# A change to a kernel

A Trainium2 kernel in Tile. Each change is traced through the code before it is run; then its result is given, and at the end why.

## The inputs

From the reference program:

~~~python
D_MODEL = 1024
BATCH = 1
SEQ = 256
DEPTH = 2
DEC_BATCH = 8
DEC_SEQ = 1
PAST_LEN = 256
PAGE_SIZE = 128
HEAD_DIM = 64
D_SB = D_MODEL // 2
D_RWKV = D_MODEL // 2
N_HEADS_SB = D_SB // HEAD_DIM
N_HEADS_RWKV = D_RWKV // HEAD_DIM
RANK_DECAY = D_MODEL // 16
RANK_ICLR = D_MODEL // 16
RANK_GATE = D_MODEL // 8
SB_COLS = 3 * D_SB
RWKV_SPLITS = [D_RWKV, 2 * D_RWKV, 3 * D_RWKV, 3 * D_RWKV + RANK_DECAY, 3 * D_RWKV + RANK_DECAY + RANK_ICLR]
RWKV_COLS = 3 * D_RWKV + RANK_DECAY + RANK_ICLR + RANK_GATE
IN_COLS = SB_COLS + RWKV_COLS
Q_BLOCK = 128
SB_BIAS_LO = -7.0
SB_BIAS_HI = -4.0
S5_GROUP = 16
S5_GROUPS = D_MODEL // S5_GROUP
S5_STATE = 64
D_FF = ((8 * D_MODEL // 3 + 127) // 128) * 128
N_EVEN = (DEPTH + 1) // 2
N_ODD = DEPTH // 2
DN_ALPHA = (2.0 * DEPTH) ** 0.25
DN_BETA = (8.0 * DEPTH) ** -0.25
LN_EPS = 1e-5
GN_EPS = 64e-5
kernel_name = 'hybrid_sb_rwkv7_s5_macaron_deepnorm_step'
_first_inputs = setup_inputs
_narrow_inputs = setup_inputs
~~~

The reference program's inputs, by name, type and shape:

~~~text
x_prompt: float32 [1, 256, 1024]
x_sample: float32 [8, 1, 1024]
cache_k_sb: float32 [1, 20, 128, 8, 64]
cache_v_sb: float32 [1, 20, 128, 8, 64]
page_table: int32 [8, 2]
state_wkv: float32 [1, 8, 8, 64, 64]
state_shift: float32 [1, 8, 1792]
state_s5: float32 [1, 8, 64, 64, 2]
ln_g: float32 [2, 3, 1024]
ln_b: float32 [2, 3, 1024]
ffn1_wg: float32 [2, 1024, 2816]
ffn1_wu: float32 [2, 1024, 2816]
ffn1_wd: float32 [2, 2816, 1024]
ffn2_wg: float32 [2, 1024, 2816]
ffn2_wu: float32 [2, 1024, 2816]
ffn2_wd: float32 [2, 2816, 1024]
w_in_even: float32 [1, 1024, 3328]
w_out_even: float32 [1, 1024, 1024]
sb_bias: float32 [1, 8]
mu_shift: float32 [1, 1792]
w0: float32 [1, 512]
w_w2: float32 [1, 64, 512]
a0: float32 [1, 512]
w_a2: float32 [1, 64, 512]
w_g2: float32 [1, 128, 512]
k_k: float32 [1, 512]
k_a: float32 [1, 512]
r_k: float32 [1, 8, 64]
gn_g: float32 [1, 512]
gn_b: float32 [1, 512]
lam_re: float32 [1, 64, 64]
lam_im: float32 [1, 64, 64]
log_dt: float32 [1, 64]
b_re: float32 [1, 64, 64, 16]
b_im: float32 [1, 64, 64, 16]
c_re: float32 [1, 64, 16, 64]
c_im: float32 [1, 64, 16, 64]
d_skip: float32 [1, 1024]
w_glu_out: float32 [1, 1024, 1024]
w_glu_gate: float32 [1, 1024, 1024]
~~~

## The kernel

This version passes the check below. Parts that the changes do not touch are left out, as marked.

~~~python
import math
from contextlib import ExitStack, contextmanager
import numpy as np
import concourse.bass as bass
import concourse.tile as tile
from concourse import mybir
F32 = mybir.dt.float32
F32R = mybir.dt.float32r
BF16 = mybir.dt.bfloat16
I32 = mybir.dt.int32
AF = mybir.ActivationFunctionType
ALU = mybir.AluOpType
AX = mybir.AxisListType
PSUM = bass.MemoryType.PSUM
DRAM = bass.MemoryType.DRAM
NP = 256
NB = 8
NT = NP + NB
NO = NT + 2
D = 1024
KD = 8
KF = 22
ALPHA = 4.0 ** 0.25
LN_EPS = 1e-5
GN_EPS = 64e-5
NEG = -1e30
EXP_LN = 6
PIO2 = (1.5703125, 0.00048375129699707031, 7.549789948768648e-08)
LN2 = (0.693359375, -2.12194440e-4)
BPC = 8
G1 = 3
# ... lines 32 to 39 stand in the diff
NVEC = 138
BURST = 4
C_ONES = 0
C_BONE = 128
C_GRAM = 256
C_ID = 384
C_TRI = 512
C_SEL = 640
C_ALL = 768
C_LVL = 896
C_SCAN = 1280
C_HEAD = C_SCAN + NT
C_DM = C_HEAD + 8
C_CEN = C_DM + 64
NCST = C_CEN + 128
def constants():
    c = np.zeros((128, NCST), np.float32)
    p = np.arange(128)[:, None]
    f = np.arange(128)[None, :]
    c[:, C_ONES:C_ONES + 128] = 1.0 / D
    c[:, C_BONE:C_BONE + 128] = (p // 64 == f // 64)
    t = f % 64
    c[:, C_GRAM:C_GRAM + 128] = np.where(f < 64, t > p % 64, t >= p % 64)
    c[:, C_ID:C_ID + 128] = (p == f)
    c[:, C_TRI:C_TRI + 128] = -1.0 * (p >= f)
    half, b, h = p // 64, (p // 8) % 8, p % 8
    g, m, bb = f // 32, (f % 32) // 8, f % 8
    c[:, C_SEL:C_SEL + 128] = (g % 2 == half) & (b == bb) & (h == 2 * m + g // 2)
    c[:, C_ALL:C_ALL + 128] = -1.0
    for i in range(6):
        w = 2 ** i
        t = np.arange(64)[None, :]
        s = p % 64
        c[:, C_LVL + 64 * i:C_LVL + 64 * i + 64] = ((t // w) % 2 == 1) & (s // w == t // w - 1)
    c[:, C_SCAN:C_SCAN + NT] = 1.0
    c[:, C_SCAN:C_SCAN + NP:64] = 0.0
    c[:, C_SCAN + NP:C_SCAN + NT] = 0.0
    c[:, C_HEAD:C_HEAD + 8] = (p % 32 == np.arange(8)[None, :])
    f = np.arange(64)[None, :]
    c[:, C_DM:C_DM + 64] = (p % 64 == f)
    f = np.arange(128)[None, :]
    c[:, C_CEN:C_CEN + 128] = (p == f) - (p // 64 == f // 64) / 64.0
    return c
def select():
    p, i, g = np.arange(128)[:, None, None], np.arange(4)[None, :, None], np.arange(32)[None, None, :]
    return (p == 4 * g + i).astype(np.float32)
def gu(layer, f, first):
    o = []
    if first:
        for k in range(KD):
            for m in range(G1):
                o += [(f + "_wg", layer, k, m), (f + "_wu", layer, k, m)]
    for m in range(G1 if first else 0, KF):
        o += [(f + "_wg", layer, k, m) for k in range(KD)]
        o += [(f + "_wu", layer, k, m) for k in range(KD)]
    o += [(f + "_wd", layer, k, m) for m in range(KD) for k in range(KF)]
# ... lines 96 to 102 stand in the diff
GG = 2
def odd_order():
    def glu(k, ms):
        return [(w, 0, k, m) for m in ms for w in ("w_glu_out", "w_glu_gate")]
    o = []
    for k in range(KD - 1):
        o += glu(k, range(GG))
    for k in range(KD - 1):
        o += glu(k, [GG])
    for k in range(KD - 1, KD):
        o += glu(k, range(GG + 1))
    for m in range(GG + 1, KD):
        o += [("w_glu_out", 0, k, m) for k in range(KD)]
        o += [("w_glu_gate", 0, k, m) for k in range(KD)]
    return o
def weight_order():
    return (gu(0, "ffn1", True) + even_order() + gu(0, "ffn2", True)
            + gu(1, "ffn1", True) + odd_order() + gu(1, "ffn2", True))
def chunks(n):
    at, sizes = [0], [2, 4] + [2 * G1] * (KD - 1)
    while at[-1] < n:
        at.append(min(n, at[-1] + (sizes.pop(0) if sizes else BPC)))
    return at
SPLIT = 3
BANKS = dict(A=2, B=3, C=1, D=2)
class Stream:
    def __init__(self, tc, dram, order, raw_p, w_p, ahead):
        self.tc, self.nc, self.dram, self.order = tc, tc.nc, dram, order
        self.raw_p, self.w_p, self.ahead = raw_p, w_p, ahead
        self.at = chunks(len(order))
        self.n = len(self.at) - 1
        self.cur = 0
        self.next_load = 0
        self.next_split = 0
        self.pos = 0
        self.tiles, self.raws = {}, []
        self.hold = False
        self.after = None
    def load(self, c):
        nc = self.nc
        w = (self.at[c + 1] - self.at[c]) * 128
        raw = self.raw_p.tile([128, BPC * 128], F32, tag="raw", name="raw")
        with ExitStack() as e:
            if self.after:
                e.enter_context(self.tc.issue_after(self.after.ins))
            nc.sync.dma_start(out=raw[:, :w], in_=self.dram[c, :, :w])
        self.raws.append(raw)
    def split(self, c):
        nc = self.nc
        raw = self.raws.pop(0)
        w = (self.at[c + 1] - self.at[c]) * 128
        wh = self.w_p.tile([128, BPC * 128], F32R, tag="wh", name="wh")
        wl = self.w_p.tile([128, BPC * 128], F32R, tag="wl", name="wl")
        nc.scalar.copy(wh[:, :w], raw[:, :w])
        nc.vector.tensor_tensor(out=wl[:, :w], in0=raw[:, :w], in1=wh[:, :w], op=ALU.subtract)
        self.tiles[c] = (wh, wl)
    def take(self, key):
        assert self.order[self.pos] == key, (self.order[self.pos], key)
        if self.pos == self.at[self.cur + 1]:
            self.cur += 1
        c, b = self.cur, self.pos - self.at[self.cur]
        while self.next_load < min(c + 1 + self.ahead, self.n):
            self.load(self.next_load)
            self.next_load += 1
        while self.next_split < min(c + 1 + SPLIT * (not self.hold), self.n):
            self.split(self.next_split)
            self.next_split += 1
        self.pos += 1
        if b == 0:
            self.tiles.pop(c - 1, None)
        wh, wl = self.tiles[c]
        return wh[:, b * 128:(b + 1) * 128], wl[:, b * 128:(b + 1) * 128]
class Trunk:
    def __init__(self, ctx, tc, a, order):
        self.tc, self.nc, self.a = tc, tc.nc, a
        nc = self.nc
        def pool(n, b, **k):
            return ctx.enter_context(tc.tile_pool(name=n, bufs=b, **k))
        self.const = pool("const", 1)
        self.xp = pool("xp", 1)
# ... lines 183 to 185 left out
        self.ws = Stream(tc, a["w"], order, pool("raw", 3), pool("w", 4), 3)
# ... lines 187 to 217 left out
    def banks(self, **groups):
        self.groups = {tag: list(g) for tag, g in groups.items()}
    def ps(self, shape, name, tag="mm"):
        g = self.groups[tag].pop(0)
        self.groups[tag].append(g)
        t = self.psum.tile([128, 512], F32, tag=g, name=name, bufs=BANKS[g])
        n = int(np.prod(shape[1:]))
        t = t[:shape[0], :n]
        if len(shape) == 3:
            t = t.rearrange("p (a b) -> p a b", b=shape[2])
        elif len(shape) == 4:
            t = t.rearrange("p (a b c) -> p a b c", b=shape[2], c=shape[3])
        return t
    def block(self, ps, key, xh, xl, start, stop, full=False):
        wh, wl = self.ws.take(key)
        mm = self.nc.tensor.matmul
# ... lines 234 to 236 left out
        mm(ps, lhsT=wh, rhs=xh, start=start, stop=False)
        mm(ps, lhsT=wh, rhs=xl, start=False, stop=False)
# ... lines 239 to 245 left out
    def advance(self):
        with self.tc.issue_after(self.last_v.ins):
            next(self.side, None)
    def new_r(self, ln, raw=True, tmp=None, pool=False):
        nc = self.nc
        self.r = self.xp.tile([128, KD, NT], F32, tag="r", name="r")
        self.raw = raw
        self.dk = tmp or (lambda: self.sp.tile([128, NT], F32, tag="h", name="dk"))
        self.add = (nc.gpsimd if pool else nc.vector).tensor_tensor
        if raw:
            self.rh = self.xp.tile([128, KD, NO], F32R, tag="rh", name="rh")
            self.rl = self.xp.tile([128, KD, NO], F32R, tag="rl", name="rl")
            s = slice(ln * 16, ln * 16 + 16)
            nc.gpsimd.tensor_copy(self.rh[:, :, NT:NO], self.gbh[:, s].rearrange("p (k t) -> p k t", t=2))
            nc.gpsimd.tensor_copy(self.rl[:, :, NT:NO], self.gbl[:, s].rearrange("p (k t) -> p k t", t=2))
        self.acc = self.sp.tile([128, NT], F32, tag="acc", name="acc", bufs=1)
        self.sq = self.sp.tile([128, NT], F32, tag="sq", name="sq", bufs=1)
    def put_r(self, ln, m, ps, base=None):
        nc = self.nc
        mm = nc.tensor.matmul
# ... lines 266 to 273 left out
        if self.raw:
            last = [nc.scalar.activation(self.rh[:, m, :NT], r, AF.Copy, scale=self.g(ln, m))]
# ... lines 276 to 279 left out
        if m == H - 1:
            mu = self.ps([128, NT], "mu", "ms")
            mm(mu, lhsT=self.ones, rhs=self.acc, start=True, stop=True)
            self.nmu = self.xp.tile([128, NT], F32, tag="mu", name="nmu")
            nc.scalar.activation(self.nmu, mu, AF.Copy, scale=-float(KD // H))
            nc.vector.scalar_tensor_tensor(out=self.acc, in0=self.nmu, scalar=float(H), in1=self.acc, op0=ALU.mult, op1=ALU.add)
        for k in () if m < H - 1 else range(H) if m < H else [m]:
# ... lines 287 to 289 left out
            last = [nc.scalar.activation(t, d, AF.Square)]
# ... lines 291 to 300 left out
        if self.raw:
            self.last_v = nc.vector.scalar_tensor_tensor(out=self.rl[:, m, :NT], in0=r, scalar=self.g(ln, m),
                                                         in1=self.rh[:, m, :NT], op0=ALU.mult, op1=ALU.subtract)
# ... lines 304 to 307 left out
    def stats(self):
# ... lines 309 to 311 left out
        nc.scalar.activation(d2, self.dl, AF.Square)
        self.rstd = self.xp.tile([128, NT], F32, tag="rstd", name="rstd")
        self.last_v = tt(out=self.rstd, in0=self.var, in1=d2, op=ALU.subtract)
        nc.scalar.activation(self.rstd, self.rstd, AF.Sqrt, bias=self.eps[:, 0:1])
# ... lines 316 to 324 left out
    def norm_block(self, ln, k, split=True):
        nc = self.nc
        nc.scalar.activation(self.xn[:, k, :], self.unit(k), AF.Identity, scale=self.g(ln, k), bias=self.b(ln, k))
# ... lines 328 to 337 left out
    def new_x(self, split=True):
        self.xn = self.xp.tile([128, KD, NT], F32, tag="xn", name="xn")
        if split:
            self.new_h()
    def new_h(self):
        self.xh = self.xp.tile([128, KD, NT], F32R, tag="xh", name="xh")
        self.xl = self.xp.tile([128, KD, NT], F32R, tag="xl", name="xl")
# ... lines 345 to 352 left out
    def ffn(self, layer, f, ln_in, ln_out, raw=True):
        nc = self.nc
        with ExitStack() as ctx:
# ... lines 356 to 361 left out
            ps = [self.ps([128, NO if raw_in else NT], f"raw{i}") for i in range(2 * G1)]
            xh, xl = (self.rh, self.rl) if raw_in else (self.xh, self.xl)
            for k in range(KD):
                if not raw_in:
                    self.split_block(k)
                for m in range(G1):
                    for i, w in enumerate(("_wg", "_wu")):
# ... lines 369 to 383 left out
            else:
                self.new_x()
                done = 0
                for m in range(G1):
# ... lines 388 to 390 left out
                    nc.scalar.activation(sg, tg, AF.Silu, bias=bg)
                    h = self.sp.tile([128, NT], F32, tag="h", name="h")
                    nc.vector.scalar_tensor_tensor(out=h, in0=tu, scalar=bu, in1=sg, op0=ALU.add, op1=ALU.mult)
                    nc.scalar.activation(hh[:, m, :], h, AF.Copy, scale=0.5)
# ... lines 395 to 410 left out
            self.new_r(ln_out, raw)
            for m in range(KD):
# ... lines 413 to 417 left out
                    self.advance()
                self.ws.hold = m == KD - 2
                if first and m == KD - 2:
                    for _ in self.side:
                        pass
            self.stats()
    def even(self, ln_in, ln_out):
        with ExitStack() as ctx:
            self.rw = ctx.enter_context(self.tc.tile_pool(name="rw", bufs=1))
            self._even(ctx, ln_in, ln_out)
    def tw(self, shape, name, bufs=None, tag=None, dt=F32):
        return self.rw.tile(shape, dt, tag=tag or name, name=name, bufs=bufs)
    def slot(self, shape, name, dt=F32):
        return self.rw.tile(shape, dt, tag="slot", name=name, bufs=11)
    def page(self, shape, name):
        return self.rw.tile(shape, F32, tag="pg", name=name, bufs=5)
    def tmp(self, shape, name):
        return self.rw.tile(shape, F32, tag="tmp", name=name, bufs=6)
    def in_proj(self, mb, ps, raw):
        nc, a = self.nc, self.a
        if raw:
            t, bias = self.fix(ps)
            src, kw = t, dict(bias=bias)
        else:
            src, kw = ps[:, :NT], {}
        if mb < WR:
            which, m = divmod(mb, 4)
            dst = (self.q_t, self.k_t, self.v_t)[which][:, m, :]
            nc.scalar.activation(dst, src, AF.Identity, scale=0.125 if which == 0 else 1.0, **kw)
            return
        i = mb - WR
        pb = self.tw([128, NT + 1], "pb", bufs=4)
        nc.gpsimd.memset(pb[:, 0:1], 0.0)
        nc.scalar.activation(pb[:, 1:], src, AF.Identity, **kw)
        nc.gpsimd.tensor_copy(self.sh_out[:, i, :], pb[:, NP:NP + 1 + NB])
        df = self.tw([128, NT], "df", tag="pb", bufs=4)
        nc.gpsimd.tensor_tensor(out=df[:, :NP], in0=pb[:, 0:NP], in1=pb[:, 1:NP + 1], op=ALU.subtract)
        nc.gpsimd.tensor_tensor(out=df[:, NP:], in0=self.sh_in[:, i, :], in1=pb[:, NP + 1:], op=ALU.subtract)
        if mb == WDA:
            dst = self.wda
        elif mb == WGD:
            dst = self.gd
        else:
            dst = getattr(self, {WR: "r_t", WKR: "kr_t", WVR: "vr_t"}[mb // 4 * 4])[:, mb % 4, :]
        nc.vector.scalar_tensor_tensor(out=dst, in0=df, scalar=self.v(V_MU, i), in1=pb[:, 1:], op0=ALU.mult, op1=ALU.add)
    def _even(self, ctx, ln_in, ln_out):
        nc, a, cst = self.nc, self.a, self.cst
        mm = nc.tensor.matmul
        raw = ln_in is not None
        bone = cst[:, C_BONE:C_BONE + 128]
        lora = [self.page([128, 512], f"lora{i}") for i in range(2)]
        g2 = self.tw([128, 512], "g2")
        for i in range(2):
            h, o = slice(64 * i, 64 * i + 64), slice(64 - 64 * i, 128 - 64 * i)
            nc.scalar.dma_start(out=lora[i][h], in_=a["lora"][h])
            nc.gpsimd.memset(lora[i][o], 0.0)
        nc.scalar.dma_start(out=g2, in_=a["g2"])
        self.sh_in = self.tw([128, 14, NB], "sh_in")
        nc.scalar.dma_start(out=self.sh_in, in_=a["shift"])
        self.sh_out = self.tw([128, 14, NB + 1], "sh_out")
        sbb = self.tw([128, 8], "sbb")
        nc.scalar.dma_start(out=sbb, in_=a["sb_bias"])
        pt = self.tw([128, 16], "pt", dt=I32)
        nc.scalar.dma_start(out=pt, in_=a["pages"].to_broadcast([128, 16]))
        iot = self.tw([128, 16], "iot", dt=I32)
        nc.gpsimd.iota(iot, pattern=[[0, 16]], base=0, channel_multiplier=1)
        idx = self.tw([128, 16], "idx", dt=I32)
        nc.gpsimd.tensor_scalar(out=idx, in0=pt, scalar1=128.0, scalar2=None, op0=ALU.mult)
        nc.gpsimd.tensor_tensor(out=idx, in0=idx, in1=iot, op=ALU.add)
        hv = self.tw([128, 16], "hv")
        nc.gpsimd.tensor_scalar(out=hv[:, 0:8], in0=self.vec[:, V_W0:V_W0 + 8], scalar1=0.5, scalar2=None, op0=ALU.mult)
        nc.gpsimd.tensor_scalar(out=hv[:, 8:12], in0=self.vec[:, V_KA:V_KA + 4], scalar1=0.5, scalar2=None, op0=ALU.mult)
        nc.gpsimd.tensor_scalar(out=hv[:, 12:16], in0=self.vec[:, V_KA:V_KA + 4], scalar1=-0.5, scalar2=1.0,
                                op0=ALU.mult, op1=ALU.add)
        idb = self.tw([128, 128], "idb", dt=BF16)
        nc.gpsimd.tensor_copy(idb, self.ident)
        nmb = self.tw([128, 256], "nmb", dt=BF16)
        nc.gpsimd.memset(nmb[:, 128:256], 0.0)
        nc.gpsimd.tensor_scalar(out=nmb[:, 0:128], in0=cst[:, C_TRI:C_TRI + 128], scalar1=-NEG, scalar2=None, op0=ALU.mult)
        self.wda = self.tmp([128, NT], "wda")
# ... lines 498 to 504 stand in the diff
        self.new_x()
        for i, mb in enumerate(FIRST_IN):
            self.in_proj(mb, ps[i], True)
# ... lines 508 to 528 stand in the diff
        side, samples, states = self.other_half(bone, sbb, idb, nmb), self.samples(sbb, idx), self.sample_rwkv()
        tokens = self.rwkv_tokens(bone)
        while self.stage < 1:
            next(side)
        self.last = [self.last_mm]
        for i, _ in enumerate(self.rwkv_inverse()):
            if self.stage < 3:
                next(side)
            if i < BURST:
                next(side)
            if i >= 4 and i % 3 == 2:
                next(tokens, None)
            if i > 5 and (i % 2 or i > 24):
                next(samples, None)
        while self.stage < 3:
            next(side)
        for _ in tokens:
            pass
        gate = self.rwkv_gate()
        for i, _ in enumerate(self.rwkv_chain(bone)):
            next(gate, None)
            next(side, None)
            next(side, None)
            if i in (0, 4, 7, 10, 13):
                next(states, None)
            next(samples, None)
            if i % 4 == 0:
                next(samples, None)
        for _ in states:
            next(side, None)
            next(samples, None)
        self.rwkv_out(3, bone)
        self.stage = 4
        for c in range(3):
            self.split_out(self.YT, 4, slice(c * 64, c * 64 + 64))
        self.split_out(self.YT, 4, slice(192, NT))
        for _ in samples:
            next(side, None)
        for _ in side:
            pass
        self.new_r(ln_out, tmp=lambda: self.tmp([128, NT], "dk"), pool=True)
        for m in range(KD):
            self.ws.hold = m == KD - 1
            ps = self.ps([128, NT], "po", ("mm", "rk")[m % 2])
            for k in range(4, 8):
                self.block(ps, ("w_out_even", 0, k, m), self.oh[:, k, :], self.ol[:, k, :], k == 4, k == 7)
            self.put_r(ln_out, m, ps, self.xn[:, m, :])
        self.stats()
# ... lines 577 to 588 stand in the diff
        self.stage = 3
        yield from self.attention(sbb, idb, nmb)
        for s in (slice(0, 128), slice(128, NP)):
            self.split_out(self.q_t, 0, s)
            yield
        while not self.sampled:
            yield
        self.split_out(self.q_t, 0, slice(NP, NT))
        while self.stage < 4:
            yield
        for m in range(KD):
            ps = self.ps([128, NT], "po", ("mm", "at")[m % 2])
            self.last = [self.gv] if m else []
            with self.behind():
                for k in range(4):
                    self.block(ps, ("w_out_even", 0, k, m), self.oh[:, k, :], self.ol[:, k, :], k == 0, k == 3)
            nc.vector.scalar_tensor_tensor(out=self.xn[:, m, :], in0=self.xn[:, m, :], scalar=ALPHA, in1=ps,
                                           op0=ALU.mult, op1=ALU.add)
            yield
    def samples(self, sbb, idx):
        self.sampled = False
        yield from self.sample_scores(sbb, idx)
        yield from self.sample_values(idx)
        self.sampled = True
    def proj(self, mb):
        ps = self.ps([128, NT], "pi")
        for k in range(KD):
            with self.behind():
                self.block(ps, ("w_in_even", 0, k, mb), self.xh[:, k, :], self.xl[:, k, :], k == 0, k == KD - 1)
            if k % 2 and k < KD - 1:
                yield
        self.in_proj(mb, ps, False)
        yield
    def load_exp_ln(self):
        return self.nc.scalar.add_instruction(mybir.InstLoadActFuncSet(
            act_func_set_id=EXP_LN, name=self.nc.get_next_instruction_name(), engine=mybir.EngineType.Activation, ins=[], outs=[]))
    def rwkv_first(self, lora, hv):
        nc = self.nc
        mm = nc.tensor.matmul
        wa = self.tmp([128, NT], "wa")
        nc.scalar.activation(wa[0:64], self.wda[0:64], AF.Tanh)
        nc.vector.tensor_copy(wa[64:128], self.wda[64:128])
        nc.scalar.activation(self.gd, self.gd, AF.Tanh, scale=0.5)
        nc.vector.tensor_scalar(out=self.gd, in0=self.gd, scalar1=0.5, scalar2=0.5, op0=ALU.mult, op1=ALU.add)
        self.lw, self.ti = self.slot([128, 4, NT], "lw"), self.slot([128, 4, NT], "ti")
        for m in range(4):
            pz = self.ps([128, NT], "pz", "rk")
            mm(pz, lhsT=lora[0][:, m * 128:m * 128 + 128], rhs=wa, start=True, stop=True)
            nc.scalar.activation(self.lw[:, m, :], pz, AF.Tanh, scale=0.5, bias=hv[:, m:m + 1])
            pa = self.ps([128, NT], "pa", "rk")
            mm(pa, lhsT=lora[1][:, m * 128:m * 128 + 128], rhs=wa, start=True, stop=True)
            last = nc.scalar.activation(self.ti[:, m, :], pa, AF.Tanh, scale=0.5, bias=hv[:, 4 + m:5 + m])
        with self.tc.issue_after(last.ins):
# ... lines 642 to 652 stand in the diff
        mm = nc.tensor.matmul
        E1 = self.slot([128, 4, 4, 65], "E1")
        En = self.slot([128, 4, NP], "En")
        nc.gpsimd.memset(E1[:, :, :, 0:1], 1.0)
        self.sv = sv = self.sp.tile([128, 4, 6, NB], F32, tag="h", name="sv")
        ar = self.xp.tile([128, 4, 4, 2, 64], F32, tag="rl", name="ar")
        self.AR = lambda m, h2, c: ar[h2 * 64:h2 * 64 + 64, m, c]
        self.K = K = self.slot([128, 4, NP], "K")
        self.B = B = self.slot([128, 4, NP], "B")
        self.eC = self.tw([128, 4, 4], "eC")
        scan_mask = cst[:, C_SCAN:C_SCAN + NT]
        c4 = lambda t: t.rearrange("p (c t) -> p c t", t=64)
        yield
        for m in range(4):
            kr, lw, ti = self.kr_t[:, m, :], self.lw[:, m, :], self.ti[:, m, :]
            sq = self.tmp([128, NT], "t0")
            nc.scalar.activation(sq, kr, AF.Square, scale=self.v(V_KK, m))
            pn = self.ps([128, NT], "pn", "rk")
            mm(pn, lhsT=bone, rhs=sq, start=True, stop=True)
            rn = self.tmp([128, NT], "t1")
            nc.vector.tensor_scalar(out=sq, in0=pn, scalar1=1e-24, scalar2=None, op0=ALU.max)
            self.rsqrt(rn, sq)
            kk = self.tmp([128, NT], "kk")
            nc.vector.scalar_tensor_tensor(out=kk, in0=kr, scalar=self.v(V_KK, m), in1=rn, op0=ALU.mult, op1=ALU.mult)
            nc.vector.tensor_scalar(out=lw, in0=lw, scalar1=1.0, scalar2=None, op0=ALU.add)
            cs = self.tmp([128, NT], "cs")
            nc.vector.tensor_tensor_scan(out=cs, data0=scan_mask, data1=lw, initial=0.0, op0=ALU.mult, op1=ALU.add)
            with self.tc.issue_after(self.tables.ins):
                nc.scalar.activation(E1[:, m, :, 1:65], c4(cs[:, :NP]), AF.Exp, scale=-CW)
                nc.scalar.copy(self.eC[:, m, :, None], E1[:, m, :, 64:65])
# ... lines 683 to 693 stand in the diff
            nc.gpsimd.tensor_tensor(out=K[:, m, :], in0=kf[:, :NP], in1=En[:, m, :], op=ALU.mult)
            for i, x in ((2, kf), (4, kk), (5, kki)):
                nc.gpsimd.tensor_copy(sv[:, m, i, :], x[:, NP:])
            yield
        for m in range(4):
            r = self.r_t[:, m, :]
            nc.vector.tensor_tensor(out=ar[:, m, :, 1, :], in0=c4(r[:, :NP]), in1=E1[:, m, :, 1:65], op=ALU.mult)
            nc.gpsimd.tensor_copy(sv[:, m, 0, :], r[:, NP:])
    def rwkv_tokens(self, bone):
        nc = self.nc
        self.GK = [self.slot([128, 8, 128], f"GK{i}") for i in range(2)]
        yield from self.gram(self.K, self.GK, "at")
        for src, name in ((self.B, "BT"), (self.K, "KT")):
            dst = self.slot([128, 16, 64], name)
            setattr(self, name, dst)
            yield from self.to_tokens(src, dst)
        while self.stage < 2:
            yield
        self.bon = self.slot([128, 4, NT], "bon")
        for m in range(4):
            vr = self.vr_t[:, m, :]
            nc.gpsimd.tensor_copy(self.sv[:, m, 3, :], vr[:, NP:])
            rk = self.tmp([128, NT], "t0")
            nc.vector.scalar_tensor_tensor(out=rk, in0=self.r_t[:, m, :], scalar=self.v(V_RK, m), in1=self.ti[:, m, :],
                                           op0=ALU.mult, op1=ALU.mult)
            pb = self.ps([128, NT], "pbn", "at")
            nc.tensor.matmul(pb, lhsT=bone, rhs=rk, start=True, stop=True)
            nc.vector.tensor_tensor(out=self.bon[:, m, :], in0=vr, in1=pb, op=ALU.mult)
        yield
        self.VT = self.slot([128, 16, 64], "VT")
        yield from self.to_tokens(self.vr_t, self.VT)
    def to_tokens(self, src, dst):
        nc = self.nc
        d = dst.rearrange("p (m x) j -> p m x j", m=4)
        for m2 in range(2):
            ps = self.ps([128, 4, 128], "tok", "at")
            for i in range(4):
                m, w = 2 * m2 + i // 2, i % 2
                nc.tensor.matmul(ps[:, i, :], lhsT=src[:, m, w * 128:w * 128 + 128], rhs=self.ident, is_transpose=True,
                                 start=True, stop=True)
            for h2 in range(2):
                for c2 in range(2):
                    o = d[h2 * 64:h2 * 64 + 64, 2 * m2:2 * m2 + 2, c2::2, :]
                    i = ps[c2 * 64:c2 * 64 + 64].rearrange("p (m w) j -> p m w j", m=2)[:, :, :, h2 * 64:h2 * 64 + 64]
                    nc.scalar.copy(o, i)
            yield
    def gram(self, x, out, banks):
        nc = self.nc
        gm = self.cst[:, C_GRAM:C_GRAM + 128]
        for q in range(4):
            ps = self.ps([128, 4, 128], "gram", banks)
            for c in range(4):
                for h2 in range(2):
                    h = slice(64 * h2, 64 * h2 + 64)
                    last = nc.tensor.matmul(ps[h, c, :], lhsT=x[h, q, c * 64:c * 64 + 64], rhs=self.AR(q, h2, c), start=True, stop=True)
            nc.vector.tensor_tensor(out=out[q // 2][:, q % 2 * 4:q % 2 * 4 + 4, :], in0=ps,
                                    in1=gm[:, None, :].to_broadcast([128, 4, 128]), op=ALU.mult)
            if banks == "rk":
                self.last[0] = last
            yield
    def rwkv_inverse(self):
        nc, cst = self.nc, self.cst
        mm = nc.tensor.matmul
        H = [slice(0, 64), slice(64, 128)]
        self.GB = GB = [self.slot([128, 8, 128], f"GB{i}") for i in range(2)]
        yield from self.gram(self.B, GB, "rk")
        i64 = cst[:, C_DM:C_DM + 64]
        ib = i64[:, None, :].to_broadcast([128, 8, 64])
        self.gate = self.slot([128, 4, NT], "X")
        X = self.gate.rearrange("p m t -> p (m t)")[:, :1024].rearrange("p (x j) -> p x j", j=64)
        XT = self.slot([128, 16, 64], "XT")
        S = [slice(0, 8), slice(8, 16)]
        def pairs(ps, lhsT, rhs):
            for j in range(8):
                for h in H:
                    self.last[0] = self.anchor = mm(ps[h, j, :], lhsT=lhsT(h, j), rhs=rhs(h, j), start=True, stop=True)
        for lv in range(6):
            lm = cst[:, None, C_LVL + 64 * lv:C_LVL + 64 * lv + 64].to_broadcast([128, 8, 64])
            P = {}
            for i, s in enumerate(S):
                NTl = self.tw([128, 8, 64], "ss", bufs=2)
                nc.vector.tensor_tensor(out=NTl, in0=GB[i][:, :, 0:64], in1=lm, op=ALU.mult)
                ps = self.ps([128, 8, 64], "pP", "rk")
# ... lines 777 to 786 left out
            for i, s in enumerate(S):
                if lv < 5:
                    ps = self.ps([128, 8, 64], "pX", "rk")
# ... lines 790 to 792 left out
                ps = self.ps([128, 8, 64], "pXT", "rk")
# ... lines 794 to 797 left out
    def rwkv_chain(self, bone):
        nc = self.nc
        mm = nc.tensor.matmul
        H = [slice(0, 64), slice(64, 128)]
        GB, GK, XT, BT, KT, VT = self.GB, self.GK, self.XT, self.BT, self.KT, self.VT
        self.YT = self.slot([128, 4, NT], "YT")
        S = None
        for c in range(4):
            gi = lambda G, m, h, w: G[m // 2][H[h], m % 2 * 4 + c, w * 64:w * 64 + 64]
            pw = self.ps([128, 4, 64], "pW", "rk")
            for m in range(4):
                for h2, h in enumerate(H):
                    self.last[0] = self.anchor = mm(pw[h, m, :], lhsT=gi(GK, m, h2, 0), rhs=VT[h, m * 4 + c, :], start=m == 0, stop=c == 0 and m == 3)
            if c:
                for m in range(4):
                    for h2, h in enumerate(H):
# ... lines 814 to 816 left out
            nc.scalar.activation(Wn, pw, AF.Copy, scale=-1.0)
            pu = self.ps([128, 4, 64], "pU", "rk")
# ... lines 819 to 824 left out
            psn = self.ps([128, 4, 64], "pS", "rk")
# ... lines 826 to 839 left out
            py = self.ps([128, 4, 64], "pY", "rk")
            for m in range(4):
                for h2, h in enumerate(H):
# ... lines 843 to 849 left out
            if c < 3:
                self.rwkv_out(c, bone)
        nc.sync.dma_start(out=self.a["p_wkv"], in_=S)
    def rwkv_gate(self):
        nc = self.nc
        for m in range(4):
            pg = self.ps([128, NT], "pgt", "at")
            nc.tensor.matmul(pg, lhsT=self.g2[:, m * 128:m * 128 + 128], rhs=self.gd, start=True, stop=True)
            nc.scalar.activation(self.gate[:, m, :], pg, AF.Copy, scale=self.v(V_GG, m))
# ... lines 859 to 861 left out
    def rwkv_out(self, c, bone):
        nc = self.nc
        mm = nc.tensor.matmul
# ... lines 865 to 867 left out
        t_ = lambda name: self.tmp([128, 4, n], name)
        yc = self.ps([128, 4, n], "pgm", "rk")
        mm(yc, lhsT=self.cst[:, C_CEN:C_CEN + 128], rhs=self.YT[:, :, s], start=True, stop=True)
        sq, o, x = t_("t0"), t_("t1"), t_("t2")
        nc.scalar.activation(sq, yc, AF.Square)
        h = t_("t3")
        nc.vector.tensor_tensor(out=h, in0=yc, in1=self.gate[:, :, s], op=ALU.mult)
        pv = self.ps([128, 4, n], "pgv", "rk")
        self.gv = mm(pv, lhsT=bone, rhs=sq, start=True, stop=True)
        with self.tc.issue_after(self.tables.ins):
            nc.scalar.activation(o, pv, AF.Ln, scale=1.0 / 64, bias=self.eps[:, 1:2])
            exp = nc.scalar.activation(o, o, AF.Exp, scale=-0.5)
        if last:
            self.table(AF.Sqrt, exp)
        nc.scalar.activation(x, pv, AF.Identity, scale=-0.5 / 64, bias=self.eps[:, 3:4])
        nc.scalar.activation(sq, o, AF.Square)
# ... lines 884 to 893 left out
    def attention(self, sbb, idb, nmb):
        nc, cst = self.nc, self.cst
        mm = nc.tensor.matmul
        tri = cst[:, C_TRI:C_TRI + 128]
        neg1 = cst[:, C_ALL:C_ALL + 128]
        vtok = self.vtok.rearrange("p a b -> p (a b)")[:, :1024].rearrange("p (w c) -> p w c", w=2)
        zb, sp = {}, {}
        att = lambda name: self.tw([128, 384], "att", bufs=6)
        def scores(h):
            m, H = h // 2, slice(h % 2 * 64, h % 2 * 64 + 64)
            z = self.ps([128, 384], "z", "at")
            mm(z[:, 0:256], lhsT=self.k_t[H, m, 0:128], rhs=self.q_t[H, m, 0:256], start=True, stop=False)
            mm(z[:, 0:256], lhsT=idb, rhs=nmb, start=False, stop=True)
            mm(z[:, 256:384], lhsT=self.k_t[H, m, 128:256], rhs=self.q_t[H, m, 128:256], start=True, stop=False)
            mm(z[:, 256:384], lhsT=idb, rhs=nmb[:, 0:128], start=False, stop=True)
            zb[h], sp[h] = att("zb"), att("sp")
            nc.scalar.activation(zb[h], z, AF.Identity, bias=sbb[:, h:h + 1])
            self.softplus(sp[h], zb[h])
        def weights(h):
            pc = self.ps([128, 384], "pcs", "at")
# ... lines 914 to 917 left out
        def values(h):
            m, H = h // 2, slice(h % 2 * 64, h % 2 * 64 + 64)
            po = self.ps([128, NP], "pov", "at")
            w = zb[h]
            mm(po[H, :], lhsT=vtok[:, 0, h * 64:h * 64 + 64], rhs=w[:, 0:256], start=True, stop=False)
            mm(po[H, 128:256], lhsT=vtok[:, 1, h * 64:h * 64 + 64], rhs=w[:, 256:384], start=False, stop=True)
            nc.scalar.copy(self.q_t[H, m, :NP], po[H])
        def tokens(m):
            ps = self.ps([128, 2, 128], "pvt", "at")
            for w in range(2):
                mm(ps[:, w, :], lhsT=self.v_t[:, m, w * 128:w * 128 + 128], rhs=self.ident, is_transpose=True, start=True, stop=True)
            nc.scalar.copy(vtok[:, :, m * 128:m * 128 + 128], ps)
        for h in range(10):
            m = h // 2
            if h in (0, 2, 4, 6):
                yield from self.proj(WV + m)
# ... lines 934 to 937 left out
            if h == 6:
                nc.sync.dma_start(out=self.a["kv_out"][:, 1], in_=self.v_t)
# ... lines 940 to 946 left out
    def softplus(self, o, z):
        nc = self.nc
        nc.scalar.activation(o, z, AF.Abs)
        nc.scalar.activation(o, o, AF.Exp, scale=-1.0)
        nc.scalar.activation(o, o, AF.Ln, bias=1.0)
        nc.vector.scalar_tensor_tensor(out=o, in0=z, scalar=0.0, in1=o, op0=ALU.max, op1=ALU.add)
    def sample_scores(self, sbb, idx):
        nc, cst, a = self.nc, self.cst, self.a
        mm = nc.tensor.matmul
        pq = self.ps([8, 512], "pq", "sa")
        for m in range(4):
            mm(pq[:, m * 128:m * 128 + 128], lhsT=self.q_t[:, m, NP:NT], rhs=self.ident, start=True, stop=True)
# ... lines 959 to 986 left out
    def sample_values(self, idx):
        nc, cst, a = self.nc, self.cst, self.a
        mm = nc.tensor.matmul
        z, sp = self.z_s, self.sp_s
        pc = self.ps([128, NB, 2, 8], "pc", "sa")
        mm(pc, lhsT=cst[:, C_TRI:C_TRI + 128], rhs=sp, start=True, stop=False)
# ... lines 993 to 1006 left out
        for g in range(2):
            for i in range(8):
                e = 8 * g + i
                if i == 0:
                    po = self.ps([128, 512], "pso", "sa")
# ... lines 1012 to 1024 left out
        pt = self.ps([128, 128], "pst", "sa")
        mm(pt, lhsT=oc.rearrange("p g d -> p (g d)"), rhs=self.ident, is_transpose=True, start=True, stop=True)
        for g in range(2):
            for h2 in range(2):
                i = pt[g * 64:g * 64 + 64, :].rearrange("p (b r) -> p r b", b=4)[:, h2:8:2, :]
                nc.vector.tensor_copy(self.q_t[h2 * 64:h2 * 64 + 64, :, NP + 4 * g:NP + 4 * g + 4], i)
    def sample_rwkv(self):
        nc, cst, a = self.nc, self.cst, self.a
        mm = nc.tensor.matmul
        pv = self.ps([48, 512], "psv", "rk")
# ... lines 1035 to 1049 left out
        sa = self.tw([128, 32], "ssa")
# ... lines 1051 to 1057 left out
        for h in range(4):
# ... lines 1059 to 1064 left out
            nc.vector.tensor_reduce(out=sa[:, s], in_=t, axis=AX.X, op=ALU.add)
# ... lines 1066 to 1070 left out
            nc.vector.tensor_tensor(out=t, in0=bi(sa), in1=bj(5), op=ALU.mult)
# ... lines 1072 to 1078 left out
        py = self.ps([128, 32], "psy", "rk")
# ... lines 1080 to 1108 left out
    def s5_first(self, scr):
        nc, a, cst = self.nc, self.a, self.cst
        mm = nc.tensor.matmul
# ... lines 1112 to 1121 left out
        def rint(o, x, scale):
            vs(out=o, in0=x, scalar1=scale, scalar2=None, op0=M)
# ... lines 1124 to 1278 left out
    def s5_second(self, pool, scr):
# ... lines 1280 to 1313 left out
        for s in range(Q // SR):
# ... lines 1315 to 1324 left out
            next(load)
            for lv in range(6):
# ... lines 1327 to 1331 left out
                if lv == 4:
                    yield
                    next(load)
# ... lines 1335 to 1379 left out
    def odd(self, ln_in, ln_out):
        nc, a = self.nc, self.a
        mm = nc.tensor.matmul
        Q = 32
        H = [slice(0, 64), slice(64, 128)]
        with ExitStack() as ctx:
# ... lines 1386 to 1404 left out
            for k in range(KD):
                t = self.unit(k)
                kw = dict(scale=self.g(ln_in, k), bias=self.b(ln_in, k))
                nc.scalar.activation(us[:, k, :, 8:72], t[:, :NP].rearrange("p (c j) -> p j c", j=4), AF.Identity, **kw)
                nc.scalar.activation(us[:, k, 0, 0:8], t[:, NP:], AF.Identity, **kw)
                if k == 0:
                    nc.scalar.activation(us[:, k, 3, 72:80], t[:, NP:], AF.Identity, **kw)
# ... lines 1412 to 1423 left out
            for k in range(KD):
                nc.scalar.activation(self.xn[:, k, :], self.r[:, k, :], AF.Identity, scale=self.g(ln_in, k), bias=self.b(ln_in, k))
# ... lines 1426 to 1474 left out
                py = self.ps([128, 4, 72], "py", "yb")
# ... lines 1476 to 1501 left out
            def gate_blocks(ks, ms):
                for k in ks:
                    for m in ms:
                        for i, w in enumerate(("w_glu_out", "w_glu_gate")):
# ... lines 1506 to 1508 left out
            def run(blocks):
                for _ in blocks:
                    pass
            def fill(n=1):
                nonlocal free
                n = min(n, free) if begun else 0
                for _ in range(n):
                    next(blocks)
# ... lines 1517 to 1538 left out
            self.new_r(ln_out, tmp=lambda: tl("dk", 72).rearrange("p q c -> p (q c)")[:, :NT])
            for m in range(KD):
# ... lines 1541 to 1548 left out
                tanh = nc.scalar.activation(t, pg, AF.Tanh, scale=0.5)
# ... lines 1550 to 1559 left out
def trunk(tc, a, order):
    nc = tc.nc
    with ExitStack() as ctx:
# ... lines 1563 to 1568 left out
        with tc.tile_pool(name="s5p", bufs=1) as keep:
            with tc.tile_pool(name="s5s", bufs=1) as scr:
# ... lines 1571 to 1573 left out
                for _ in t.side:
                    pass
# ... lines 1576 to 1589 left out
def _weights(inp, order):
    at = chunks(len(order))
    o = np.zeros((len(at) - 1, BPC, 128, 128), np.float32)
    c = 0
    v = {}
    for i, (name, layer, k, m) in enumerate(order):
# ... lines 1596 to 1598 left out
        c += i == at[c + 1]
        o[c, i - at[c]] = v[name][layer, k, :, m, :]
    return o.transpose(0, 2, 1, 3).reshape(len(at) - 1, 128, BPC * 128)
# ... lines 1602 to 1622 left out
def host_inputs(inp, order):
    x = np.concatenate([inp["x_prompt"][0], inp["x_sample"][:, 0]])
    state = inp["state_wkv"][0].reshape(8, 8, 2, 32, 64).transpose(2, 0, 1, 3, 4)
    ins = {
        "w": _weights(inp, order), "x": _columns(x), "cst": constants(), "sel": select(), "vec": _vectors(inp),
        "lora": np.concatenate([inp["w_w2"][0], inp["w_a2"][0]]), "g2": inp["w_g2"][0],
# ... lines 1629 to 1645 left out
def kernel(**inputs):
    import concourse.bacc as bacc
    from concourse.bass_utils import run_bass_kernel_spmd
# ... lines 1649 to 1660 left out
~~~

## The check

Each version is built for the chip and then run in the instruction-level simulator with its race detector on. The run must end, and the outputs must be finite and agree with the reference within bounds. A version can fail by a data race, a semaphore race, a deadlock, NaN or inf, wrong values, a read of memory that it has not written, or a refusal by the build. The simulator fills memory that was never written with NaN and refuses most reads of bytes that still belong to an earlier tile. Tile gives a tile its slot at its first write; tiles of one tag take their slots in the order in which the code first writes them, while other ready work may be reordered; a deadlock over slots is found when the kernel is built.

## Change 1, to the kernel above

~~~diff
--- before.py
+++ after.py
@@ -32,8 +32,9 @@
 CW = 0.5 * math.exp(-0.5)
 WQ, WK, WV, WR, WKR, WVR, WDA, WGD = 0, 4, 8, 12, 16, 20, 24, 25
 FIRST_IN = [WDA, WKR, WKR + 1, WKR + 2, WKR + 3, WGD]
-NEXT_IN = [WR + i for i in range(4)]
-LAST_IN = list(range(4)) + [WVR + i for i in range(4)] + list(range(4, 12))
+SOON_IN = [WQ, WQ + 1]
+NEXT_IN = [WR, WQ + 2, WR + 1, WQ + 3, WR + 2, WR + 3]
+LAST_IN = [WVR + i for i in range(4)] + list(range(4, 12))
 V_LN = 0
 V_MU = 96
 V_W0, V_A0, V_KK, V_KA, V_RK, V_GG, V_GB = (110 + 4 * i for i in range(7))
@@ -96,7 +97,7 @@
     return o
 def even_order():
     o = [("w_in_even", 0, k, m) for k in range(KD) for m in FIRST_IN]
-    o += [("w_in_even", 0, k, m) for m in NEXT_IN + LAST_IN for k in range(KD)]
+    o += [("w_in_even", 0, k, m) for m in SOON_IN + NEXT_IN + LAST_IN for k in range(KD)]
     o += [("w_out_even", 0, k, m) for m in range(KD) for k in range(4)]
     o += [("w_out_even", 0, k, m) for m in range(KD) for k in range(4, 8)]
     return o
@@ -498,7 +499,7 @@
         self.gd = self.sp.tile([128, NT], F32, tag="sg", name="gd")
         self.kr_t = self.slot([128, 4, NT], "kr_t")
         self.banks(mm="A", rk="B", sa="C", at="D", ms="D")
-        ps = [self.ps([128, NO], f"raw{i}", t) for i, t in enumerate(("rk", "rk", "rk", "at", "at", "mm"))]
+        ps = [self.ps([128, NO], f"raw{i}", t) for i, t in enumerate(("rk", "rk", "rk", "at", "at", "sa"))]
         for k in range(KD):
             for i, mb in enumerate(FIRST_IN):
                 self.block(ps[i], ("w_in_even", 0, k, mb), self.rh[:, k, :], self.rl[:, k, :], k == 0, k == KD - 1)
@@ -508,21 +509,25 @@
             if i == 1:
                 for k in range(KD):
                     self.norm_block(ln_in, k)
-        self.rwkv_first(lora, hv)
-        prep = self.rwkv_prep(hv, bone)
-        next(prep)
-        self.r_t = self.slot([128, 4, NT], "r_t")
-        for mb in NEXT_IN:
-            next(prep, None)
-            for _ in self.proj(mb):
-                pass
-        for _ in prep:
-            pass
         qk = self.xp.tile([128, 2, 4, NT], F32, tag="r", name="qk")
         self.q_t, self.k_t = qk[:, 0], qk[:, 1]
         vv = self.xp.tile([128, 2, 4, NO], F32, tag="rh", name="vv")
         self.v_t = vv[:, 0, :, :NT]
         self.vtok = vv[:, 1]
+        for mb in SOON_IN:
+            for _ in self.proj(mb):
+                pass
+        self.rwkv_first(lora, hv)
+        prep = self.rwkv_prep(hv, bone)
+        next(prep)
+        self.r_t = self.slot([128, 4, NT], "r_t")
+        for i, mb in enumerate(NEXT_IN):
+            if i < 4:
+                next(prep)
+            for _ in self.proj(mb):
+                pass
+        for _ in prep:
+            pass
         self.g2 = g2
         self.stage = 0
         self.last = []
@@ -577,12 +582,11 @@
     def other_half(self, bone, sbb, idb, nmb):
         nc, a = self.nc, self.a
         self.vr_t = self.slot([128, 4, NT], "vr_t")
-        for mb in LAST_IN[:4]:
+        for mb in LAST_IN[:8]:
             yield from self.proj(mb)
-        self.stage = 1
-        for mb in LAST_IN[4:12]:
-            yield from self.proj(mb)
-            if mb == LAST_IN[7]:
+            if mb == LAST_IN[1]:
+                self.stage = 1
+            if mb == LAST_IN[3]:
                 self.stage = 2
         nc.sync.dma_start(out=a["shift_out"], in_=self.sh_out)
         nc.sync.dma_start(out=a["kv_out"][:, 0], in_=self.k_t)
@@ -642,11 +646,12 @@
             self.tables = self.load_exp_ln()
     def rsqrt(self, o, x):
         nc = self.nc
+        s = self.tmp([128, NT], "t2")
         with self.tc.issue_after(self.tables.ins):
             nc.scalar.activation(o, x, AF.Ln)
             nc.scalar.activation(o, o, AF.Exp, scale=-0.5)
-        nc.vector.scalar_tensor_tensor(out=x, in0=x, scalar=-0.5, in1=o, op0=ALU.mult, op1=ALU.mult)
-        nc.vector.tensor_tensor(out=x, in0=x, in1=o, op=ALU.mult)
+            nc.scalar.activation(s, o, AF.Square)
+        nc.vector.scalar_tensor_tensor(out=x, in0=x, scalar=-0.5, in1=s, op0=ALU.mult, op1=ALU.mult)
         nc.vector.scalar_tensor_tensor(out=o, in0=x, scalar=1.5, in1=o, op0=ALU.add, op1=ALU.mult)
     def rwkv_prep(self, hv, bone):
         nc, cst = self.nc, self.cst
@@ -683,11 +688,10 @@
                 nc.scalar.activation(sv[:, m, 1, :], cs[:, NP:], AF.Exp, scale=-CW)
                 nc.scalar.activation(En[:, m, :], cs[:, :NP], AF.Exp, scale=CW)
             kki = self.tmp([128, NT], "kki")
-            nc.vector.tensor_scalar(out=kki, in0=ti, scalar1=0.5, scalar2=0.5, op0=ALU.mult, op1=ALU.add)
+            nc.scalar.activation(kki, ti, AF.Copy, scale=0.5, bias=0.5)
             nc.vector.tensor_tensor(out=kki, in0=kki, in1=kk, op=ALU.mult)
             kf = ti
-            nc.vector.tensor_scalar(out=kf, in0=ti, scalar1=hv[:, 8 + m:9 + m], scalar2=hv[:, 12 + m:13 + m],
-                                    op0=ALU.mult, op1=ALU.add)
+            nc.scalar.activation(kf, ti, AF.Identity, scale=hv[:, 8 + m:9 + m], bias=hv[:, 12 + m:13 + m])
             nc.vector.tensor_tensor(out=kf, in0=kf, in1=kr, op=ALU.mult)
             nc.vector.tensor_tensor(out=ar[:, m, :, 0, :], in0=c4(kk[:, :NP]), in1=E1[:, m, :, 0:64], op=ALU.mult)
             nc.vector.tensor_tensor(out=B[:, m, :], in0=kki[:, :NP], in1=En[:, m, :], op=ALU.mult)
~~~

### Trace

1. The hunks, in order.
   - Lists: `SOON_IN` is new, `NEXT_IN` mixes WR with WQ+2 and WQ+3, and `LAST_IN` shrinks from 16 to 12 entries.
   - `even_order`: the weight stream gets `SOON_IN` first.
   - `_even`, raw tiles: the sixth accumulator moves from group "mm" (A) to "sa" (C, one bank).
   - `_even`, body: `qk` (tag "r") and `vv` (tag "rh") are made earlier, two Q projections go before `rwkv_first`, and `next(prep)` runs only for `i < 4`.
   - `other_half`: the loop covers `LAST_IN[:8]` and the stage marks move.
   - `rsqrt`: a new tile `s` of tag "tmp", and a ScalarE Square replaces a VectorE multiply.
   - `rwkv_prep`: `kki` and `kf` move from VectorE to ScalarE.

2. Weight order. `take` asserts `self.order[self.pos] == key`.
   - After the 48 `FIRST_IN` keys the list gives mb = 0, 1, then 12, 2, 13, 3, 14, 15, then 20..23, 4..11, each with k = 0..7.
   - The code runs SOON (0, 1), NEXT (12, 2, 13, 3, 14, 15), then `LAST_IN[:8]` = 20..23, 4..7, then `proj(WV + m)` at h = 0, 2, 4, 6, which is 8..11.
   - The number of keys is 26 × 8, as before: 6 + 2 + 6 + 12 = 26. `_weights` is built from the same list. The order agrees.

3. Names at the first Q projection. `in_proj` evaluates `(self.q_t, self.k_t, self.v_t)[which]`, so all three must exist for mb = 0. The lines `self.q_t, self.k_t = qk[:, 0], qk[:, 1]` and `self.v_t = vv[:, 0, :, :NT]` now stand before the SOON loop. `r_t` is made before the NEXT loop, and `vr_t` at the start of `other_half`, before mb = 20. The operands `xh`, `xl` come from `norm_block`, run for all k at `i == 1` of the FIRST loop. Every name is set before use.

4. Does the early `qk` take tag "r" while `self.r` is still needed?
   - The printed readers of the old `r` through `unit(k)` are the eight `norm_block` calls, all before the SOON loop.
   - The output base is `self.xn`, a different tag.
   - In `_even` the old `rh` is read only by the FIRST blocks, and `vv` is first written no earlier than the V projection.
   - The write of `q_t[:, 0, :]` therefore waits for reads that are earlier in program order and depend on nothing later. It can delay, not deadlock.

5. PSUM. FIRST tiles take B three times, D twice, C once: exactly 3 + 2 + 1 buffers. Each tile has [128, 266] fp32 = 1064 bytes, inside a 2 KiB bank. The SOON `pi` tiles use A, whose two banks are now free of `raw5`. The next printed user of "sa" is `pq` in `sample_scores`; `raw5` is consumed by `in_proj` of WGD well before. `rwkv_first` uses "rk" after `raw0..2` are consumed. The Trainium skill's PSUM page says a group's first matmul clears the bits of its whole bank; each tile here has its own bank, so no group clears another's bits.

6. Generator counts. `rwkv_prep` has one early yield and four in its first loop. `next(prep)` before the loop uses the first, and i = 0..3 use the other four, so the bare `next` never ends the generator. The remainder reads `r_t` for m = 0..3; NEXT contains 12, 13, 14, 15, all complete by then. `proj` and `behind()` were already called in the earlier version before the printed `self.last = []`, so the state `behind` sees there has no new name; its body is left out.

7. Stages.
   - Each `proj` yields four times. Stage 1 is set on the 9th `next(side)`, after mb 20 and 21; stage 2 on the 17th, after mb 23; stage 3 on the 33rd.
   - In the inverse loop, i = 0..3 make eight calls, reaching 17 at i = 3, then one per trip, reaching 33 at i = 19 if the inverse is that long. Otherwise `while self.stage < 3: next(side)` finishes it.
   - Stage 2 guards `bon` and `VT`, which read all of `vr_t`; mb 23 is the last writer, so the mark is right.
   - `samples` reads `q_t[:, m, NP:NT]`; all four WQ blocks are now written before any of it.
   - The early stage-3 call at i = 19 runs only up to the first yield of `proj(WV)`, on bank A, so it takes no "at" bank from the token transposes.

8. Does the slot order of tag "slot" (11) change into a deadlock?
   - Previously GB0 was written before `vr_t`; now `vr_t` is written first. The order is kr_t, lw, ti, E1, En, K, B and r_t (8 in all), then vr_t, GB0, GB1.
   - When X is written, kr_t, lw, E1 and En have no readers left, since prep has ended.
   - Then ti, K, B, r_t, vr_t, GB0, GB1, X, XT, GK0, GK1 make 11, and BT looks like a twelfth.
   - B's last readers are the transposes of `to_tokens`, which go into two "at" banks, and D has two. Both groups can run before BT has a slot, so B is released and BT takes it. KT does the same with K.
   - `bon` follows likewise: `rk` for four m needs four of six "tmp" buffers, after which r_t and ti are free.
   - None of that depends on whether GB0 or `vr_t` came first, and token progress still reaches `bon` after stage 2. No cycle.

9. Does the sixth "tmp" tile per trip deadlock six buffers?
   - First writes go sq, rn, s, kk, cs, kki.
   - At m = 0, `wda` and `wa` may be held. They are released by `rwkv_first`, whose instructions need nothing from prep.
   - At m = 1, writing the new kki with sq, rn, s, kk and cs held needs the kki of m = 0 released. Its readers (the B product and the gpsimd copies for `sv`) are from trip 0.
   - At m = 3 the picture is the same, and no trip needs more than six of its own.
   - Each wait points backwards. SBUF does not grow, since the tag keeps six buffers and [128, NT] is a shape it already holds.

10. `rsqrt` values. Old: x = -0.5·x·o, then ·o. New: s = o², x = -0.5·x·s. Both give o·(1.5 − 0.5·x·o²). At the floor x = 1e-24, o is about 1e12 and s about 1e24, inside fp32; the product is near −0.5. `s` is written by Square before the VectorE read. The ScalarE page of the Trainium skill lists square and identity with a 1 ULP budget, so the step keeps its accuracy.

11. `kki` and `kf`. `AF.Copy, scale=0.5, bias=0.5` gives 0.5·ti + 0.5, as the VectorE line did; the ScalarE page of the Trainium skill gives out = func(scale·in + bias), with immediates allowed. `AF.Identity` with `scale=hv[:, 8 + m:9 + m]` and `bias=hv[:, 12 + m:13 + m]` uses [128, 1] operands, the same two columns as before, written by gpsimd in `_even`. In place on `ti` it is elementwise at equal addresses, and `kki` reads `ti` earlier in the code, so the overwrite is ordered after that read. Copy, Identity and Square already mix with Exp and Ln in `rwkv_out`, under the same table load. One residual is whether the builder takes a nonzero float bias on Copy; softplus passes `bias=1.0` on Ln, and the engine accepts an immediate.

12. Weighing. No step ends in a fault. The riskiest accesses are the early write of `q_t` into the "r" buffer, closed by all `norm_block` reads standing before it, and the sixth "tmp" tile, closed by every wait pointing to an earlier trip. What remains is the unseen body of `behind`, `fix` and the sample lines. The forecast is a pass.

Verdict before the run: it passes the check (chance of passing: 86 in 100).

### Result

The version passed the check. It also gave the right result on a Trainium2 chip.

## Why change 1 passed

A near version read memory that it had not written, or went out of bounds:

~~~text
RuntimeError: Attempt to read data for sbuf tensor r_t_3445 (id: 519) accessed memory that's potentially conflicting with
  - gx7_973 (line 1224, 
~~~

From that version to this one:

~~~diff
--- before.py
+++ after.py
@@ -522,6 +522,7 @@
         next(prep)
         self.r_t = self.slot([128, 4, NT], "r_t")
-        for mb in NEXT_IN:
-            next(prep, None)
+        for i, mb in enumerate(NEXT_IN):
+            if i < 4:
+                next(prep)
             for _ in self.proj(mb):
                 pass
~~~

The place most easily broken is the interleaving of `prep` with the new six-entry `NEXT_IN`. `rwkv_prep` yields five times: once before its first loop, four times inside it. Its tail has no yield and reads `self.r_t[:, m, :]` for m = 0 to 3. The earlier kernel made one `next(prep)` and four `next(prep, None)` calls, so the tail could run only in `for _ in prep`, after all four R projections.

`if i < 4:` keeps that count: one early call plus four uses all five yields, and the tail runs after WR to WR + 3 are traced.

The near version calls `next(prep, None)` on all six trips. At i = 4 the call resumes past the last yield and traces the tail before `proj(WR + 2)`. By then WR, WQ + 2, WR + 1 and WQ + 3 are done, so `r_t` blocks 2 and 3 have no writer.

The message names a read of `r_t_3445` whose bytes conflict with `gx7_973`, which fits that read; block 2, the first unwritten one in the tail's order, is likely the one refused, but the message prints no index. The deciding rule comes from the code's yield count; that such a read is refused comes from the check and the message.

The trace in hindsight. Step 6 decided it: five yields, five calls, and the tail left to `for _ in prep`. Step 12 ranked the early `q_t` write and the sixth "tmp" tile above it, though the near run failed at the `r_t` read.

Step 8, "E1, En, K, B and r_t": `B` is written before `K` in each trip; the count of 8 stands. Step 11, "Copy, Identity and Square already mix with Exp and Ln in `rwkv_out`": the printed lines there have Square and Identity but no Copy.

Steps 3 and 4 lean on the unprinted `unit` and part of `norm_block`, step 6 on `behind`, step 8 on left-out readers. The pass settles the float bias on Copy, and that the slot orders build.

To carry over. When a loop that advances a generator gains entries, count the yields against the `next` calls, and check that any tail without a yield is reached only after the writes it reads have been traced.
